# A change to a kernel

A Trainium2 kernel in raw Bass. Each change is traced through the code before it is run; then its result is given, and at the end why.

## The inputs

From the reference program:

~~~python
D_MODEL = 1024
BATCH = 1
SEQ = 256
DEPTH = 2
DEC_BATCH = 8
DEC_SEQ = 16
PAST_LEN = 512
CHUNK = 64
N_A = max(1, DEPTH // 2)
N_B = DEPTH - N_A
EPS = 1e-6
D_FF = 2816
PLE_DIM = 256
SSM_EXPAND = 2
D_INNER = SSM_EXPAND * D_MODEL
SSM_HEAD_DIM = 64
SSM_HEADS = D_INNER // SSM_HEAD_DIM
SSM_GROUPS = 4
SSM_HPG = SSM_HEADS // SSM_GROUPS
D_STATE = 128
CONV_W = 4
GN = SSM_GROUPS * D_STATE
CONV_DIM = D_INNER + 2 * GN
IN_A = D_INNER + CONV_DIM + SSM_HEADS
SSD_CHUNK = CHUNK
MLA_HEADS = 16
Q_LORA = 512
KV_LORA = 256
QK_NOPE = 64
QK_ROPE = 32
V_HEAD = 64
ROPE_BASE = 10000.0
ATTN_SCALE = (QK_NOPE + QK_ROPE) ** -0.5
Q_BLOCK = 128
kernel_name = 'yoco_ssd_mla_macaron_stream_step'
~~~

The reference program's inputs, by name, type and shape:

~~~text
x_prompt: float32 [1, 256, 1024]
x_sample: float32 [8, 16, 1024]
p_prompt: float32 [2, 1, 256, 256]
p_sample: float32 [2, 8, 16, 256]
state_conv: float32 [1, 8, 3, 3072]
state_ssm: float32 [1, 8, 32, 64, 128]
cache_kv_latent: float32 [8, 512, 256]
cache_k_rope: float32 [8, 512, 32]
ln_ffn1: float32 [2, 1024]
w1_gate: float32 [2, 1024, 2816]
w1_up: float32 [2, 1024, 2816]
w1_down: float32 [2, 2816, 1024]
ln_mix: float32 [2, 1024]
ln_ffn2: float32 [2, 1024]
w2_gate: float32 [2, 1024, 2816]
w2_up: float32 [2, 1024, 2816]
w2_down: float32 [2, 2816, 1024]
ln_ple: float32 [2, 1024]
w_ple_in: float32 [2, 256, 1024]
w_ple_gate: float32 [2, 1024, 1024]
a_in_proj: float32 [1, 1024, 5152]
a_conv_w: float32 [1, 4, 3072]
a_conv_b: float32 [1, 3072]
a_dt_bias: float32 [1, 32]
a_A_log: float32 [1, 32]
a_D: float32 [1, 32]
a_norm: float32 [1, 2048]
a_out_proj: float32 [1, 2048, 1024]
ln_kv: float32 [1024]
w_kv_a: float32 [1024, 288]
kv_norm: float32 [256]
kr_norm: float32 [32]
w_kv_b: float32 [256, 2048]
k_norm: float32 [64]
b_w_dq: float32 [1, 1024, 512]
b_q_norm: float32 [1, 512]
b_w_q_b: float32 [1, 512, 1536]
b_qn_nope: float32 [1, 64]
b_qn_rope: float32 [1, 32]
b_w_o: float32 [1, 1024, 1024]
~~~

## The kernel

This version passes the check below. Parts that the changes do not touch are left out, as marked.

~~~python
import concourse.bass as bass
from concourse import mybir
from contextlib import ExitStack
import numpy as np
F32 = mybir.dt.float32
F32R = mybir.dt.float32r
ALU = mybir.AluOpType
ACT = mybir.ActivationFunctionType
AX = mybir.AxisListType
P = 128
D_MODEL = 1024
SEQ, STREAMS, STEPS = 256, 8, 16
TOK = SEQ + STREAMS * STEPS
TT = TOK // P
KD = D_MODEL // P
# ... lines 16 to 18 left out
D_INNER = 2048
HEADS, HD, GROUPS, N = 32, 64, 4, 128
HPG = HEADS // GROUPS
CONV_W = 4
CONV_DIM = D_INNER + 2 * GROUPS * N
KC = CONV_DIM // P
PAST = 512
MH, NOPE, ROPE, VH = 16, 64, 32, 64
QD = NOPE + ROPE
Q_LORA, KV_LORA = 512, 256
SCALE = (NOPE + ROPE) ** -0.5
EPS = 1e-6
SLOTS = 4
# ... lines 32 to 36 left out
BASE, WIDTH = {}, []
for _name, _n in STAGES:
    BASE[_name] = len(WIDTH)
    for _b in range(_n):
        WIDTH.append(DN_TILES[_b % 3] * P if _name[:2] == "dn" else
# ... lines 42 to 47 stand in the diff
        last = g == GROUPS - 1
        order += [("in", g, 0), ("in", g, 1), ("out", g - 1, 0), ("in", g, 2), ("out", g - 1, 1), ("in", g, 3), ("in", g, 4)]
        order += [] if last else [("out", g - 1, 2)]
# ... lines 51 to 55 left out
def build(nc, T):
    ctx = ExitStack()
    with ctx:
        def sb(name, shape, dt=F32, c=ctx):
            return c.enter_context(nc.sbuf_tensor(name, shape, dt))
        def sem(name):
            return ctx.enter_context(nc.semaphore(name))
# ... lines 63 to 70 left out
        ones = sb("ones", [P, P])
        std = sb("std", [P, TOK])
        rstd = sb("rstd", [P, 2, TOK])
        sqt = sb("sqt", [P, TOK])
        sqacc = sb("sqacc", [P, 2, TOK])
        rows = sb("rows", [P, 2, TT])
        bank = [ctx.enter_context(nc.psum_tensor(f"bank{i}", [P, 512], F32)) for i in range(8)]
        with ExitStack() as ffn:
            ah = sb("ah", [P, KF, TOK], F32R, ffn)
            al = sb("al", [P, KF, TOK], F32R, ffn)
            tg = sb("tg", [P, 2, TOK], F32, ffn)
            tu = sb("tu", [P, 2, TOK], F32, ffn)
        XPW = 3 + SEQ + STREAMS * (3 + STEPS)
        CW = XPW - 3
        SAMP0 = 3 + SEQ
        with ExitStack() as ssd:
            yh = sb("yh", [P, 4, TOK], F32R, ssd)
            yl = sb("yl", [P, 4, TOK], F32R, ssd)
            facc = sb("facc", [P, KD, TOK], F32, ssd)
            zs = sb("zs", [P, 4, TOK], F32, ssd)
            xsT = sb("xsT", [P, 4, TOK], F32, ssd)
            BC = sb("BC", [P, 2, TOK], F32, ssd)
            xdt = sb("xdt", [P, TT, 512], F32, ssd)
            xw = sb("xw", [P, TT, 512], F32, ssd)
            seg = sb("seg", [P, TT, 1024], F32, ssd)
            Gm = sb("Gm", [P, TOK], F32, ssd)
# ... lines 97 to 109 stand in the diff
            mask = sb("mask", [P, TT, P], F32, ssd)
            same = sb("same", [P, P], F32, ssd)
            ind = sb("ind", [P, STREAMS], F32, ssd)
            par = sb("par", [P, 2], F32, ssd)
            acsT = sb("acsT", [HEADS, TOK], F32, ssd)
            dtR = sb("dtR", [P, TT, HEADS], F32, ssd)
            aR = sb("aR", [P, TT, HEADS], F32, ssd)
            acs = sb("acs", [P, TT, HEADS], F32, ssd)
            toend = sb("toend", [P, TT, HEADS], F32, ssd)
# ... lines 119 to 124 stand in the diff
        with ExitStack() as ple:
            pin = sb("pin", [P, KD, TOK], F32, ple)
# ... lines 127 to 190 left out
        blk = sem("blk")
        x_ld = [sem(f"x_ld{i}") for i in range(2)]
# ... lines 193 to 195 left out
        h_new = sem("h_new")
        sq_done = sem("sq_done")
        sq_step = sem("sq_step")
        ms_ready = sem("ms_ready")
        std_ready = sem("std_ready")
# ... lines 201 to 211 left out
        c0_ready = sem("c0_ready")
        conv_ready = sem("conv_ready")
        conv_done = sem("conv_done")
        z_done = sem("z_done")
        dt_dve = sem("dt_dve")
        dt_act = sem("dt_act")
# ... lines 218 to 236 left out
        s1_store = sem("s1_store")
        s_ld = sem("s_ld")
        s_store = sem("s_store")
# ... lines 240 to 246 stand in the diff
        y_evac = sem("y_evac")
        y_ready = sem("y_ready")
        yh_ready = sem("yh_ready")
        yl_ready = sem("yl_ready")
        y_sq = sem("y_sq")
        f_evac = sem("f_evac")
        y_sum_ps = sem("y_sum_ps")
        y_std = sem("y_std")
# ... lines 255 to 333 left out
        out_st = sem("out_st")
        mask_ld = sem("mask_ld")
        block = ctx.enter_context(nc.Block())
        MIX, PI, PG, KV, DQ, QB, WO = (BASE[x] for x in ("mix", "pi0", "pg0", "kv", "dq", "qb", "wo"))
# ... lines 338 to 342 left out
        CRED = SLOTS
        IN_BANK = (6, 7, 1, 2, 6, 7, 6, 7, 6, 7)
        def in_block(g, b):
            return MIX + 1 + MIX_ORDER.index(("in", g, b))
# ... lines 347 to 366 stand in the diff
            return slice(t * w, (t + 1) * w)
        def bc(ap, shape, axis):
            return ap.unsqueeze(axis).broadcast_to(shape)
# ... lines 370 to 383 stand in the diff
                for r in range(SLOTS):
                    sp.wait_ge(lo_ready, i * SLOTS + (r - SLOTS + 1))
# ... lines 386 to 392 stand in the diff
                pool.wait_ge(sq_step, c[0])
            def squares(m):
                acc = sqacc[:, m % 2, :]
                for k in range(KD):
                    pool.wait_ge(h_new, 8 * m + k + 1)
                    if k == 0:
                        step(pool.tensor_tensor(acc, h[:, k, :], h[:, k, :], ALU.mult))
# ... lines 400 to 432 stand in the diff
                    pool.dma_start(acs_rows, acsT[:, :]).then_inc(const_ld, 16)
                    pool.wait_ge(const_ld, 176)
# ... lines 435 to 442 left out
                pool.dma_start(T["ssm_p"][g], S1[:, :]).then_inc(s1_store, 16)
# ... lines 444 to 446 left out
                        pool.dma_start(seg[:, t, :].rearrange("p (h l) -> p h l", h=HPG), acs_spread(g + 1, t)).then_inc(seg_ld[t], 16)
# ... lines 448 to 467 stand in the diff
            pool.dma_start(sinr[:], T["sin"]).then_inc(p_ld, 16)
            pool.memset(krow[:, :, :], 0.0).then_inc(filled, 1)
            squares(3)
            squares(4)
            pool.wait_ge(kv_done, TT)
            pool.dma_start(T["kvl"], ckv[:, :, :]).then_inc(out_st, 16)
            pool.dma_start(T["kr"], krow[:, :, NOPE:QD]).then_inc(out_st, 16)
            squares(5)
            pool.wait_ge(blk, CRED + DQ)
            pool.dma_start(qgr, T["qgr"]).then_inc(w_ld, 16)
            pool.dma_start(gr[:], T["gr"]).then_inc(w_ld, 16)
            pool.dma_start(gq[:, 0:2], T["gq"]).then_inc(w_ld, 16)
            pool.dma_start(wk[:], T["wk"]).then_inc(w_ld, 16)
            pool.dma_start(wv[:], T["wv"]).then_inc(w_ld, 16)
# ... lines 482 to 552 left out
        def _(act):
            A = nc.scalar.activation
            c = [0]
            def step(ins):
                c[0] += 1
                ins.then_inc(act_chain, 1)
                act.wait_ge(act_chain, c[0])
            def hi_split(n, i=0):
                if n >= NBLK:
                    return
                r = n % SLOTS
                act.wait_ge(raw_loaded[r], i * 16 + 16 * (n // SLOTS + 1))
                act.wait_ge(blk, i * SLOTS + (n + 1))
# ... lines 566 to 573 stand in the diff
            def gate_up(u, m=None):
                base = BASE[f"gu{u}"]
                def pair(i, n0, last=False):
                    for j in range(2):
# ... lines 578 to 580 left out
                        A(tg[:, j, :], tg[:, j, :], ACT.Silu).then_inc(sg_ready, 1)
# ... lines 582 to 584 left out
                        A(ah[:, i * 2 + (n0 // 2 + j), :], tu[:, j, :], ACT.Copy).then_inc(ah_ready, 1)
# ... lines 586 to 619 left out
            for r in range(AHEAD):
                act.wait_ge(raw_loaded[r], 16)
                A(whi[:, r, 0:WIDTH[r]], raw[:, r, 0:WIDTH[r]], ACT.Copy).then_inc(hi_ready, 1)
                if r == 0:
# ... lines 624 to 647 stand in the diff
                    act.wait_ge(in_evac, 10 * g + b + 1)
                    A(cy[:, s, 0:CW], xp[:, s, 0:CW], ACT.Identity, bias=cw[:, ch, CONV_W:CONV_W + 1],
                      scale=cw[:, ch, 0:1]).then_inc(c0_ready, 1)
                    A(cout[:, ch, 0:3], xp[:, s, SEQ:SEQ + 3], ACT.Copy)
                    A(cout[:, ch, 3:27].rearrange("p (s t) -> p s t", t=3), samp(xp[:, s, :])[:, :, STEPS:STEPS + 3],
                      ACT.Copy).then_inc(cout_ready, 1)
                if 1 <= b <= 6:
                    silu(g, b - 1)
            def out_proj(g, b):
                hi_split(out_block(g, b) + 3)
            def dt_exps():
                act.wait_ge(dt_dve, 1)
# ... lines 660 to 665 stand in the diff
                act.wait_ge(acs_ready, 1)
                A(toend[:], toend[:], ACT.Exp)
                A(eacs[:], acs[:], ACT.Exp)
                A(dec[:, 0:STREAMS, :], bank[5][:, 0:STREAMS * HEADS].rearrange("p (s h) -> p s h", h=HEADS), ACT.Exp)
                A(dec[:, STREAMS, :], bank[0][:, 128:160], ACT.Exp).then_inc(da_ready, 1)
# ... lines 671 to 676 left out
            def seg_exps(g):
                for t in range(TT):
                    A(seg[:, t, :], seg[:, t, :], ACT.Exp, scale=-1.0).then_inc(decay_ready, 1)
            def z_gate(g, i):
                act.wait_ge(in_evac, 10 * g + 7 + i)
                A(zs[:, i, :], zs[:, i, :], ACT.Silu).then_inc(z_done, 1)
# ... lines 683 to 699 stand in the diff
                in_proj(g, 3)
                if g:
                    seg_diff(g, 0)
                in_proj(g, 4)
                if g:
                    seg_diff(g, 1)
# ... lines 706 to 744 stand in the diff
            kx_hi(KD - 1)
            for b in range(3):
                hi_split(KV + b + 3)
            def token_std(m, x):
                act.wait_ge(rt_ps, x + 1)
                A(rows[:, x, :], bank[4][:, 0:TT], ACT.Sqrt, bias=EPS, scale=1.0 / D_MODEL).then_inc(row_std, 1)
            token_std(4, 0)
            norm_std(4)
            act.wait_ge(blk, CRED + PG + KD)
# ... lines 754 to 819 left out
            def key_evac(w):
                t, g = divmod(w, 2)
                act.wait_ge(key_turn_ps, w + 1)
                for x in range(2):
                    last = A(Kp[0:QD, 8 * g + 4 * x:8 * g + 4 * x + 4, tiles(t)],
# ... lines 825 to 917 left out
        def _(dve):
            V = nc.vector
            c = [0]
            def step(ins):
                c[0] += 1
                ins.then_inc(dve_chain, 1)
                dve.wait_ge(dve_chain, c[0])
            def lo_split(n, i=0):
                if n >= NBLK:
                    return
                r, w = n % SLOTS, WIDTH[n]
                dve.wait_ge(hi_ready, i * SLOTS + (n + 1))
                V.tensor_tensor(wlo[:, r, 0:w], raw[:, r, 0:w], whi[:, r, 0:w].bitcast(F32),
                                ALU.subtract).then_inc(lo_ready, 1)
            def norm_rstd(m):
                dve.wait_ge(std_ready, m + (m < 5))
                V.reciprocal(rstd[:, m % 2, :], std[:, :]).then_inc(rstd_ready, 1)
                dve.wait_ge(rstd_ready, m + (m < 5))
            def x_lo(m, k):
# ... lines 937 to 943 stand in the diff
                        n, fs = base + n0 + 2 * j, KF * u + n0 // 2 + j
                        dve.wait_ge(blk, i * SLOTS + (CRED + n + 2))
                        V.tensor_tensor(tg[:, j, :], bank[2 * j][:, 0:TOK], r, ALU.mult)
                        V.tensor_tensor(tu[:, j, :], bank[2 * j + 1][:, 0:TOK], r, ALU.mult).then_inc(gu_evac, 1)
                        lo_split(n + 4, i)
                        dve.wait_ge(sg_ready, i * 2 + (fs + 1))
                        V.tensor_tensor(tu[:, j, :], tg[:, j, :], tu[:, j, :], ALU.mult).then_inc(a_ready, 1)
                        if j == 0 or not last:
                            lo_split(n + 5, i)
                        dve.wait_ge(ah_ready, i * 2 + (fs + 1))
# ... lines 954 to 959 stand in the diff
                    pair(i, 0)
                pair(0, 2 * KF - 4, True)
            def down(u, m):
                for j in range(KD):
# ... lines 964 to 969 left out
                    dve.wait_ge(blk, CRED + n + 3)
                    V.scalar_tensor_tensor(out=h[:, j, :], in0=bank[j % 4][:, 0:TOK], scalar=0.5, in1=h[:, j, :],
                                           op0=ALU.mult, op1=ALU.add).then_inc(h_new, 1)
# ... lines 973 to 977 left out
            def ple_dve(l, m):
# ... lines 979 to 981 left out
                for j in range(KD):
# ... lines 983 to 989 left out
                    V.tensor_tensor(h[:, j, :], h[:, j, :], tp[:, j % 2, :], ALU.add).then_inc(h_new, 1)
                    if l == 0 and j:
                        kx_lo(j - 1)
            dve.sem_inc(gu_evac, 2)
            dve.sem_inc(blk, CRED)
            dve.wait_ge(x_ld[0], 32)
            dve.sem_inc(h_new, KD // 2)
            lo_split(0)
            for k in range(KD // 2):
                x_lo(0, k)
            dve.wait_ge(x_ld[1], 16)
            dve.sem_inc(h_new, KD // 2)
            for k in range(KD // 2, KD):
# ... lines 1003 to 1046 stand in the diff
                    V.tensor_scalar(dv[1], dv[0], dts[:, 0:1], None, ALU.add).then_inc(dt_dve, 1)
                if i == 0:
                    dve.wait_ge(dt_act, 1)
                    V.tensor_scalar(dv[4], dv[3], 1.0, None, ALU.add).then_inc(dt_dve, 1)
                    dve.wait_ge(dt_dve, 2)
                    step(V.reciprocal(dv[6], dv[4]))
                if i == 2:
# ... lines 1054 to 1056 left out
                    dve.wait_ge(dt_act, 2)
# ... lines 1058 to 1116 left out
            def state_add(g, r):
                dve.wait_ge(state_ps, 6 * g + 3 + r)
                for i in (2 * r, 2 * r + 1):
                    b = SORDER[i]
                    dve.wait_ge(s_dec, 8 * g + i + 1)
                    V.tensor_tensor(S[:, b, :], S[:, b, :], state_bank(g, i)[:, :], ALU.add).then_inc(state_ready, 1)
            def y_rows(g):
                dve.wait_ge(y_tile_ps, 3 * g + 3)
                for i in range(5):
                    if i < 4:
# ... lines 1127 to 1129 left out
                        dve.wait_ge(y_evac, 4 * g + i + 1)
                        V.tensor_tensor(zs[:, i, :], zs[:, i, :], xsT[:, i, :], ALU.mult).then_inc(y_ready, 1)
                    if i:
                        dve.wait_ge(yh_ready, 4 * g + i)
                        V.scalar_tensor_tensor(out=y_lo(g, i - 1), in0=zs[:, i - 1, :],
                                               scalar=ang[:, 4 * g + i - 1:4 * g + i], in1=y_hi(g, i - 1).bitcast(F32),
                                               op0=ALU.mult, op1=ALU.subtract).then_inc(yl_ready, 1)
            def out_proj(g, b):
                n = out_block(g, b)
                lo_split(n + 3)
                dve.wait_ge(blk, CRED + n + 1)
                for j in (2 * b, 2 * b + 1):
                    src = f_bank(g, j)[:, 0:TOK]
                    if g == 0:
# ... lines 1144 to 1182 stand in the diff
                    dve.wait_ge(da_ready, 1)
                for t in range(TT):
# ... lines 1185 to 1200 left out
                state_add(g, 0)
                state_add(g, 1)
                y_rows(g)
# ... lines 1204 to 1231 stand in the diff
            for b in range(3):
                lo_split(KV + b + 3)
# ... lines 1234 to 1238 left out
            dve.wait_ge(blk, CRED + KV + 3)
# ... lines 1240 to 1428 left out
        def _(pe):
            M = nc.tensor.matmul
# ... lines 1431 to 1437 left out
            def row_product(out, r, w0, w, xh_, xl_, first, last):
                M(out, xh_, whi[:, r, w0:w0 + w], start=first, stop=False)
                M(out, xh_, wlo[:, r, w0:w0 + w], start=False, stop=False)
                return M(out, xl_, whi[:, r, w0:w0 + w], start=False, stop=last)
            def weights(n, i=0):
# ... lines 1443 to 1449 stand in the diff
                def pair(i, first):
                    for j in range(2):
                        pe.wait_ge(gu_evac, i * 2 + (KF * u + j + 1))
                        for half in range(2):
                            n = base + 2 * j + half
                            weights(n, i)
                            if first and j == 0 and half == 0:
                                for k in range(KD):
                                    pe.wait_ge(xl_ready, 8 * m + k + 1)
                                    ins = product(bank[0][:, 0:TOK], n % SLOTS, k, k + 1, *X, k == 0, k == KD - 1)
# ... lines 1460 to 1466 stand in the diff
                    pair(i, False)
            def down(u, m):
                pe.wait_ge(gu_evac, 2 + KF * (u + 1))
                for j in range(KD):
                    k0 = 0
                    if j >= 4:
                        pe.wait_ge(h_new, 8 * m + j - 3)
                    for b, w in enumerate(DN_TILES):
# ... lines 1475 to 1478 left out
                        product(bank[j % 4][:, 0:TOK], n % SLOTS, 0, w, lambda k: ah[:, k0 + k, :],
                                lambda k: al[:, k0 + k, :], b == 0, b == 2).then_inc(blk, 1)
                        k0 += w
            def ple_pe(l, m):
                pe.wait_ge(pl_ready, l + 1)
                for i in range(2):
# ... lines 1485 to 1493 left out
                    ins.then_inc(blk, 1)
# ... lines 1495 to 1498 left out
                for j in range(KD):
# ... lines 1500 to 1503 left out
                    if j >= 4:
# ... lines 1505 to 1510 stand in the diff
            for k in range(KD):
                pe.wait_ge(xl_ready, 8 + k + 1)
                ins = product(bank[4][:, 0:TOK], MIX % SLOTS, k, k + 1, *X, k == 0, k == KD - 1)
            ins.then_inc(blk, 1)
            norm_sum(1)
            def in_proj(g, b):
                n = in_block(g, b)
                weights(n)
                if b >= 4:
                    pe.wait_ge(in_evac, 10 * g + b - 3 if b < 6 else 10 * g + b - 1)
                elif g and b >= 2:
                    pe.wait_ge(y_evac, 4 * (g - 1) + b)
                elif g:
                    pe.wait_ge(in_evac, 10 * g - 1 + b)
                product(bank[IN_BANK[b]][:, 0:TOK], n % SLOTS, 0, KD, *X, True, True).then_inc(blk, 1)
            def out_proj(g, b):
                n = out_block(g, b)
                weights(n)
                for x in range(2):
                    j = 2 * b + x
# ... lines 1531 to 1538 stand in the diff
                        if j == 0:
                            pe.wait_ge(yl_ready, 4 * g + k + 1)
                        ins = product(f_bank(g, j)[:, 0:TOK], n % SLOTS, 4 * x + k, 4 * x + k + 1,
                                      lambda k: y_hi(g, k % 4), lambda k: y_lo(g, k % 4), k == 0, k == 3)
                ins.then_inc(blk, 1)
# ... lines 1544 to 1551 left out
            def decay_sums():
                pe.wait_ge(dtR_ready, 1)
                for t in range(TT):
                    M(bank[0][:, 32 * t:32 * t + 32], mask[:, t, :], aR[:, t, :], start=True, stop=True)
                    M(bank[0][:, 96 + 32 * t:128 + 32 * t], ones[:, :] if t < 2 else same[:, :], aR[:, t, :],
                      start=True, stop=True)
                for t in range(TT):
                    M(bank[4][0:HEADS, tiles(t)], aR[:, t, :], mask[:, t, :], start=True, stop=True)
                M(bank[5][:, 0:STREAMS * HEADS], ones[:, :], am.rearrange("p s h -> p (s h)"), start=True,
                  stop=True).then_inc(ac_ps, 1)
# ... lines 1562 to 1596 left out
            def y_tile(g, t):
                pe.wait_ge(decay_cb_ready, 3 * g + t + 1)
                if t == 0:
                    pe.wait_ge(xw_ready, 3 * g + 3)
                    pe.wait_ge(yo_ready, 2 * g + 1)
                else:
                    pe.wait_ge(yo_ready, 2 * g + 2)
                for i in range(4):
                    if t:
                        M(bank[i][:, tiles(t)], yoff[:, t - 1, tiles(i)], ident[:, :], start=True, stop=False,
                          skip_group_check=True)
                    for e in range(2):
                        hh = 2 * i + e
                        ins = M(bank[i][HD * e:HD * e + HD, tiles(t)], xdt[:, t, hh * HD:hh * HD + HD],
                                seg[:, t, tiles(hh)], start=t == 0, stop=True, skip_group_check=True)
                ins.then_inc(y_tile_ps, 1)
            def sample_states(g, r):
                if r == 0:
                    pe.wait_ge(yo_ready, 2 * g + 2)
# ... lines 1616 to 1626 stand in the diff
                    rows32 = slice(32 * j, 32 * j + 32)
                    ins = M(state_bank(g, i)[:, :], Bm[rows32, e, :], xw[rows32, 2, :], start=True, stop=True)
                ins.then_inc(state_ps, 1)
            for g in range(GROUPS):
                last = g == GROUPS - 1
# ... lines 1632 to 1642 left out
                in_proj(g, 4)
                if g == 0:
                    dt_turn()
# ... lines 1646 to 1656 stand in the diff
                in_proj(g, 8)
                old_state(g)
                if g:
                    y_tile(g, 0)
# ... lines 1661 to 1682 stand in the diff
            def token_rows(m):
                pe.wait_ge(sq_done, m + 1)
# ... lines 1685 to 1793 left out
            def past_expand(w):
# ... lines 1795 to 1799 left out
                for k in range(2):
                    ch, cl = cTh[:, b % 2, k, tiles(st)], cTl[:, b % 2, k, tiles(st)]
                    half = slice(512 * g, 512 * g + 512)
# ... lines 1803 to 1917 left out
def kernel(**inp):
    import concourse.bacc as bacc
    from concourse.bass_utils import run_bass_kernel_spmd
    A = {k: np.asarray(v) for k, v in inp.items()}
    f32 = np.float32
    stream = np.zeros((NBLK, P, 1024), f32)
    def put(stage, blocks, first=0):
# ... lines 1925 to 2007 left out
    T = {}
    sent = {}
    for name, a in arr.items():
        sent[f"in_{name}"] = np.ascontiguousarray(a)
        T[name] = nc.dram_tensor(f"in_{name}", a.shape, F32, kind="ExternalInput").ap()
    for name, shape in outs.items():
        T[name] = nc.dram_tensor(f"out_{name}", shape, F32, kind="ExternalOutput").ap()
# ... lines 2015 to 2020 left out
    conv = got["conv"].transpose(2, 1, 0).reshape(27, CONV_DIM)
# ... lines 2022 to 2029 left out
~~~

## The check

Each version is built for the chip and then run in the instruction-level simulator with its race detector on. The run must end, and the outputs must be finite and agree with the reference within bounds. A version can fail by a data race, a semaphore race, a deadlock, NaN or inf, wrong values, a read of memory that it has not written, or a refusal by the build. The simulator fills memory that was never written with NaN and refuses most reads of bytes that still belong to an earlier tile.

## Change 1, to the kernel above

~~~diff
--- before.py
+++ after.py
@@ -42,6 +42,7 @@
                      (864, 864, 576)[_b] if _name == "kv" else 2 * 384 if _name == "qb" else 1024)
 NBLK = len(WIDTH)
 NORMS = 8
+WARM = 20
 def mix_order():
     order = [("in", 0, b) for b in range(10)]
     for g in range(1, GROUPS):
@@ -97,13 +98,10 @@
             Brow = sb("Brow", [P, TT, P], F32, ssd)
             Bm = sb("Bm", [P, 2, P], F32, ssd)
             Cm = sb("Cm", [P, STREAMS, 32], F32, ssd)
-            S = sb("S", [P, STREAMS, 512], F32, ssd)
-            S1 = sb("S1", [P, 512], F32, ssd)
             yoff = sb("yoff", [P, 2, 512], F32, ssd)
             xp = sb("xp", [P, 2, XPW + 1], F32, ssd)
             cy = sb("cy", [P, 2, XPW + 1], F32, ssd)
             cstate = sb("cstate", [P, KC, STREAMS * 3], F32, ssd)
-            cout = sb("cout", [P, KC, 3 + STREAMS * 3], F32, ssd)
             cw = sb("cw", [P, KC, CONV_W + 1], F32, ssd)
             dcol = sb("dcol", [P, 16], F32, ssd)
             ang = sb("ang", [P, 16], F32, ssd)
@@ -119,6 +117,9 @@
             eacs = sb("eacs", [P, TT, HEADS], F32, ssd)
             dec = sb("dec", [P, STREAMS + 1, HEADS], F32, ssd)
             dts = sb("dts", [HEADS, 2], F32, ssd)
+            S = sb("S", [P, STREAMS, 512], F32, ssd)
+            S1 = sb("S1", [P, 512], F32, ssd)
+            cout = sb("cout", [P, KC, 3 + STREAMS * 3], F32, ssd)
         am = Bm[:, :, :].rearrange("p a b -> p (a b)").rearrange("p (s h) -> p s h", s=STREAMS)
         dv = [seg[0:HEADS, i // 2, (i % 2) * TOK:(i % 2 + 1) * TOK] for i in range(4)] + \
              [xdt[0:HEADS, i, 0:TOK] for i in range(3)]
@@ -240,7 +241,6 @@
         y_old_ps = sem("y_old_ps")
         s_read = sem("s_read")
         s_dec = sem("s_dec")
-        conv_pool = sem("conv_pool")
         yo_ready = sem("yo_ready")
         y_tile_ps = sem("y_tile_ps")
         state_ready = sem("state_ready")
@@ -347,20 +347,18 @@
         def out_block(g, b):
             return MIX + 1 + MIX_ORDER.index(("out", g, b))
         def f_bank(g, j):
-            return bank[4 + (j % 4 if g == GROUPS - 1 or (g == GROUPS - 2 and j >= 4) else j % 2)]
+            return bank[j % 4 if g == GROUPS - 1 or (g == GROUPS - 2 and j >= 4) else 4 + j % 2]
         def state_bank(g, i):
             r = i // 2
-            if r < 2:
-                return bank[4 + i % 2 + (2 * r if g == GROUPS - 1 else 0)]
-            return bank[3 * (i % 2)] if r == 3 or g == GROUPS - 1 else bank[4 + i % 2]
+            if g == GROUPS - 1:
+                return bank[(4, 5, 6, 7, 4, 7, 5, 6)[i]]
+            return bank[3 * (i % 2) if r == 3 else 4 + i % 2]
+        NORM_BANK = (7, 3, 7, 7, 7, 7, 7, 7)
         def y_hi(g, k):
             return yh[:, k, :] if g < GROUPS - 1 else xh[:, 4 + k, :]
         def y_lo(g, k):
             return yl[:, k, :] if g < GROUPS - 1 else xl[:, 4 + k, :]
-        POOL_TILE = 2
         SORDER = [b for e in range(2) for b in range(e, STREAMS, 2)]
-        def convs_of_dve(g, b):
-            return 5 * g + b + (1 if b < POOL_TILE else 0)
         def channels(g, b):
             return 4 * g + b if b < 4 else 16 + 4 * (b - 4) + g
         def tiles(t, w=P):
@@ -370,14 +368,16 @@
         acs_rows = nc.dram_tensor("acs_rows", (HEADS, TOK), F32, kind="Internal").ap()
         def acs_spread(g, t):
             return bass.AP(acs_rows.tensor, HPG * g * TOK + t * P, [[0, P], [TOK, HPG], [1, P]])
+        def sq_in(k):
+            return (tg, tu, rstd)[k // 2][:, k % 2, :] if k < 6 else sqt[:, :] if k == 6 else sqacc[:, 1, :]
         def samp(t):
             return t[:, SAMP0:XPW].rearrange("p (s t) -> p s t", s=STREAMS)
         @block.sync
         def _(sp):
+            sp.dma_start(h[:, 0:4, :], T["x"][:, 0:4, :]).then_inc(x_ld[0], 16)
             sp.dma_start(gains[:, :, :], T["gains"]).then_inc(x_ld[0], 16)
             sp.dma_start(raw[:, 0, :], T["stream"][0]).then_inc(raw_loaded[0], 16)
-            for x in range(2):
-                sp.dma_start(h[:, 4 * x:4 * x + 4, :], T["x"][:, 4 * x:4 * x + 4, :]).then_inc(x_ld[x], 16)
+            sp.dma_start(h[:, 4:8, :], T["x"][:, 4:8, :]).then_inc(x_ld[1], 16)
             for r in range(1, SLOTS):
                 sp.dma_start(raw[:, r, :], T["stream"][r]).then_inc(raw_loaded[r], 16)
             with sp.Fori(1, NBLK // SLOTS) as i:
@@ -386,7 +386,7 @@
                     sp.dma_start(raw[:, r, :], T["stream"][i * SLOTS + r]).then_inc(raw_loaded[r], 16)
         @block.gpsimd
         def _(pool):
-            c = [0]
+            c = [KD]
             def step(ins):
                 c[0] += 1
                 ins.then_inc(sq_step, 1)
@@ -400,33 +400,18 @@
                     else:
                         step(pool.tensor_tensor(sqt[:, :], h[:, k, :], h[:, k, :], ALU.mult))
                         step(pool.tensor_tensor(acc, acc, sqt[:, :], ALU.add))
-                if m == 2:
-                    pool.wait_ge(s_store, 16 * GROUPS)
-                    pool.wait_ge(s1_store, 16 * GROUPS)
-                    pool.wait_ge(out_st, 16)
                 pool.sem_inc(sq_done, 1)
             pool.memset(ones[:, :], 1.0).then_inc(filled, 1)
             pool.memset(xp[:, :, :], 0.0).then_inc(filled, 1)
-            squares(0)
             pool.dma_start(ident[:, :], T["ident"]).then_inc(const_ld, 16)
             for t, name in ((cstate, "cstate"), (cw, "cw"), (dcol, "dcol"), (ang, "ang"), (mask, "mask"),
                             (same, "same"), (ind, "ind"), (par, "par"), (dts, "dts")):
                 pool.dma_start(t[:], T[name]).then_inc(const_ld, 16)
             squares(1)
+            c[0] += KD
             pool.wait_ge(blk, CRED + MIX)
             pool.dma_start(S[:, :, :], T["ssm"][0]).then_inc(s_ld, 16)
             pool.memset(Cm[:, :, :], 0.0).then_inc(filled, 1)
-            def conv(g):
-                pool.wait_ge(c0_ready, 6 * g + POOL_TILE + 1)
-                for k in range(1, CONV_W):
-                    step(pool.tensor_scalar(yoff[:, 0, 0:CW], xp[:, 0, k:k + CW], cw[:, channels(g, POOL_TILE), k:k + 1], None,
-                                            ALU.mult))
-                    ins = pool.tensor_tensor(cy[:, 0, 0:CW], cy[:, 0, 0:CW], yoff[:, 0, 0:CW], ALU.add)
-                    if k < CONV_W - 1:
-                        step(ins)
-                    else:
-                        ins.then_inc(conv_pool, 1)
-            conv(0)
             for g in range(GROUPS):
                 if g == 0:
                     pool.wait_ge(da_ready, 1)
@@ -448,20 +433,14 @@
                 pool.wait_ge(state_ready, 8 * g + 8)
                 pool.dma_start(T["ssm_s"][g], S[:, :, :]).then_inc(s_store, 16)
                 if g < GROUPS - 1:
-                    conv(g + 1)
                     pool.wait_ge(s_store, 16 * (g + 1))
                     pool.dma_start(S[:, :, :], T["ssm"][g + 1]).then_inc(s_ld, 16)
-                    for i in range(4):
-                        pool.wait_ge(yl_ready, 4 * g + i + 1)
-                        if g == 0 and i == 0:
-                            step(pool.tensor_tensor(sqacc[:, 0, :], zs[:, i, :], zs[:, i, :], ALU.mult))
-                        else:
-                            step(pool.tensor_tensor(sqt[:, :], zs[:, i, :], zs[:, i, :], ALU.mult))
-                            step(pool.tensor_tensor(sqacc[:, 0, :], sqacc[:, 0, :], sqt[:, :], ALU.add))
-                        pool.sem_inc(y_sq, 1)
             pool.wait_ge(cout_ready, KC)
             pool.dma_start(T["conv"], cout[:, :, :]).then_inc(out_st, 16)
-            squares(2)
+            pool.wait_ge(s_store, 16 * GROUPS)
+            pool.wait_ge(s1_store, 16 * GROUPS)
+            pool.wait_ge(out_st, 16)
+            pool.wait_ge(sq_done, 3)
             pool.dma_start(praw, T["p"][0]).then_inc(p_ld, 16)
             pool.dma_start(kvg, T["kvg"]).then_inc(p_ld, 16)
             pool.dma_start(cosr[:], T["cos"]).then_inc(p_ld, 16)
@@ -566,8 +545,9 @@
                 w = WIDTH[n]
                 A(whi[:, r, 0:w], raw[:, r, 0:w], ACT.Copy).then_inc(hi_ready, 1)
             def norm_std(m):
+                act.preload_act_table(ACT.Sqrt)
                 act.wait_ge(ms_ready, m + (m < 5))
-                A(std[:, :], bank[3 if m == 1 else 7][:, 0:TOK], ACT.Sqrt, bias=EPS, scale=1.0 / D_MODEL).then_inc(std_ready, 1)
+                A(std[:, :], bank[NORM_BANK[m]][:, 0:TOK], ACT.Sqrt, bias=EPS, scale=1.0 / D_MODEL).then_inc(std_ready, 1)
             def x_hi(m, k):
                 act.wait_ge(h_new, 8 * m + k + 1)
                 A(xh[:, k, :], h[:, k, :], ACT.Copy, scale=gains[:, m, k:k + 1]).then_inc(xh_ready, 1)
@@ -624,24 +604,25 @@
                     act.wait_ge(x_ld[0], 32)
                     for k in range(KD):
                         x_hi(0, k)
+            for k in range(KD):
+                A(sq_in(k), h[:, k, :], ACT.Square).then_inc(sq_step, 1)
             gate_up(0, 0)
             down(0, 1)
             act.wait_ge(const_ld, 160)
+            hi_split(MIX + 3)
             norm_std(1)
-            hi_split(MIX + 3)
+            hi_split(MIX + 4)
             def silu(g, b):
                 s = b % 2
-                if b == POOL_TILE:
-                    act.wait_ge(conv_pool, g + 1)
-                else:
-                    act.wait_ge(conv_ready, convs_of_dve(g, b))
+                act.wait_ge(conv_ready, 6 * g + b + 1)
                 dst = xsT[:, b, :] if b < 4 else BC[:, b - 4, :]
                 A(dst[:, 0:SEQ], cy[:, s, 0:SEQ], ACT.Silu)
                 A(dst[:, SEQ:TOK].rearrange("p (s t) -> p s t", t=STEPS), samp(cy[:, s, :])[:, :, 0:STEPS],
                   ACT.Silu).then_inc(conv_done, 1)
             def in_proj(g, b):
                 s = b % 2
-                hi_split(in_block(g, b) + 3)
+                if g or b:
+                    hi_split(in_block(g, b) + 3)
                 if b < 6:
                     ch = channels(g, b)
                     step(A(samp(xp[:, s, :])[:, :, 0:3], cstate[:, ch, :].rearrange("p (s t) -> p s t", t=3), ACT.Copy))
@@ -660,6 +641,8 @@
                 step(A(dv[2], dv[1], ACT.Abs))
                 A(dts[:, 1:2], dts[:, 1:2], ACT.Exp)
                 A(dv[3], dv[2], ACT.Exp, scale=-1.0).then_inc(dt_act, 1)
+                act.wait_ge(dt_dve, 2)
+                A(dv[5], dv[4], ACT.Ln).then_inc(dt_act, 1)
             def decay_exps():
                 act.wait_ge(ac_ps, 1)
                 A(acsT[:, :], bank[4][0:HEADS, 0:TOK], ACT.Copy)
@@ -683,17 +666,21 @@
             def y_split(g, i):
                 act.wait_ge(y_ready, 4 * g + i + 1)
                 A(y_hi(g, i), zs[:, i, :], ACT.Copy, scale=ang[:, 4 * g + i:4 * g + i + 1]).then_inc(yh_ready, 1)
+            def y_squares(g):
+                for i in range(4):
+                    act.wait_ge(yl_ready, 4 * g + i + 1)
+                    A(zs[:, i, :], zs[:, i, :], ACT.Square).then_inc(y_sq, 1)
+            def x_square(k):
+                A(facc[:, k, :], h[:, k, :], ACT.Square).then_inc(sq_step, 1)
             for g in range(GROUPS):
                 last = g == GROUPS - 1
                 if g == 0:
                     dt_exps()
                 in_proj(g, 0)
                 in_proj(g, 1)
-                if g == 0:
-                    act.wait_ge(dt_dve, 2)
-                    A(dv[5], dv[4], ACT.Ln).then_inc(dt_act, 1)
-                else:
+                if g:
                     out_proj(g - 1, 0)
+                    y_squares(g - 1)
                 in_proj(g, 2)
                 if g:
                     out_proj(g - 1, 1)
@@ -706,39 +693,46 @@
                 if g and not last:
                     out_proj(g - 1, 2)
                 in_proj(g, 5)
-                if g:
+                if g == 0:
+                    decay_exps()
+                else:
                     seg_diff(g, 2)
                 if g and not last:
                     out_proj(g - 1, 3)
                 in_proj(g, 6)
-                if g == 0:
-                    decay_exps()
-                else:
+                if g:
                     seg_exps(g)
                 in_proj(g, 7)
                 in_proj(g, 8)
-                in_proj(g, 9)
                 if g == 0:
                     for t in range(TT):
                         seg_diff(g, t)
                     seg_exps(g)
+                in_proj(g, 9)
                 for i in range(4):
                     z_gate(g, i)
                 for i in range(4):
                     y_split(g, i)
-                    if last:
-                        A(xsT[:, i, :], zs[:, i, :], ACT.Square).then_inc(y_sq, 1)
-                        if i % 2:
-                            out_proj(g - 1, 2 + i // 2)
+                    if last and i % 2:
+                        out_proj(g - 1, 2 + i // 2)
+            y_squares(GROUPS - 1)
             out_proj(GROUPS - 1, 0)
+            act.preload_act_table(ACT.Sqrt)
             act.wait_ge(y_sum_ps, 1)
-            A(std[:, :], bank[1][:, 0:TOK], ACT.Sqrt, bias=EPS, scale=1.0 / D_INNER).then_inc(y_std, 1)
-            for b in range(1, 4):
-                out_proj(GROUPS - 1, b)
-            for k in range(KD):
-                if k == 4:
-                    act.wait_ge(blk, CRED + out_block(GROUPS - 1, 3) + 1)
+            A(std[:, :], bank[4][:, 0:TOK], ACT.Sqrt, bias=EPS, scale=1.0 / D_INNER).then_inc(y_std, 1)
+            out_proj(GROUPS - 1, 1)
+            x_hi(2, 0)
+            x_hi(2, 1)
+            out_proj(GROUPS - 1, 2)
+            x_hi(2, 2)
+            x_hi(2, 3)
+            out_proj(GROUPS - 1, 3)
+            act.wait_ge(blk, CRED + out_block(GROUPS - 1, 3) + 1)
+            for k in range(4, KD):
                 x_hi(2, k)
+                x_square(k - 4)
+            for k in range(4, KD):
+                x_square(k)
             gate_up(1, 2)
             down(1, 3)
             ple_act(0, 3)
@@ -937,7 +931,7 @@
                 dve.wait_ge(xh_ready, 8 * m + k + 1)
                 V.scalar_tensor_tensor(out=xl[:, k, :], in0=h[:, k, :], scalar=gains[:, m, k:k + 1],
                                        in1=xh[:, k, :].bitcast(F32), op0=ALU.mult, op1=ALU.subtract).then_inc(xl_ready, 1)
-            def gate_up(u, m):
+            def gate_up(u, m, norm_sums=None):
                 base, r = BASE[f"gu{u}"], rstd[:, m % 2, :]
                 def pair(i, n0, last=False):
                     for j in range(2):
@@ -954,6 +948,8 @@
                         f = i * 2 + (n0 // 2 + j)
                         V.tensor_tensor(al[:, f, :], tu[:, j, :], ah[:, f, :].bitcast(F32), ALU.subtract).then_inc(al_ready, 1)
                 lo_split(base + 3)
+                if norm_sums is not None:
+                    norm_sums()
                 if m != 4:
                     norm_rstd(m)
                 with dve.Fori(0, KF // 2 - 1) as i:
@@ -1003,44 +999,52 @@
                 x_lo(0, k)
             for r in range(1, AHEAD):
                 lo_split(r)
+            dve.wait_ge(sq_step, 2)
+            step(V.tensor_tensor(sqacc[:, 0, :], sq_in(0), sq_in(1), ALU.add))
+            for k in range(2, KD):
+                dve.wait_ge(sq_step, k + 1)
+                ins = V.tensor_tensor(sqacc[:, 0, :], sqacc[:, 0, :], sq_in(k), ALU.add)
+                if k < KD - 1:
+                    step(ins)
+                else:
+                    ins.then_inc(sq_done, 1)
             gate_up(0, 0)
             down(0, 1)
             dve.wait_ge(const_ld, 160)
+            lo_split(MIX + 3)
             norm_rstd(1)
             r = rstd[:, 1, :]
-            lo_split(MIX + 3)
+            lo_split(MIX + 4)
             dve.wait_ge(filled, 2)
-            def in_proj(g, b):
+            def evac(g, b):
                 n, s = in_block(g, b), b % 2
                 dve.wait_ge(blk, CRED + n + 1)
                 src = bank[IN_BANK[b]]
                 if b < 6:
-                    ch = channels(g, b)
-                    if b == POOL_TILE + 2:
-                        dve.wait_ge(conv_pool, g + 1)
-                    elif b >= 2:
-                        dve.wait_ge(conv_ready, convs_of_dve(g, b - 2))
-                    elif g:
-                        dve.wait_ge(conv_ready, convs_of_dve(g - 1, b + 4))
                     V.tensor_tensor(xp[:, s, 3:3 + SEQ], src[:, 0:SEQ], r[:, 0:SEQ], ALU.mult)
                     V.tensor_tensor(samp(xp[:, s, :])[:, :, 3:3 + STEPS],
                                     src[:, SEQ:TOK].rearrange("p (s t) -> p s t", t=STEPS),
                                     r[:, SEQ:TOK].rearrange("p (s t) -> p s t", t=STEPS), ALU.mult).then_inc(in_evac, 1)
-                    lo_split(n + 3)
-                    if b != POOL_TILE:
-                        dve.wait_ge(c0_ready, 6 * g + b + 1)
-                        for k in range(1, CONV_W):
-                            ins = V.scalar_tensor_tensor(out=cy[:, s, 0:CW], in0=xp[:, s, k:k + CW], scalar=cw[:, ch, k:k + 1],
-                                                         in1=cy[:, s, 0:CW], op0=ALU.mult, op1=ALU.add)
-                            if k < CONV_W - 1:
-                                step(ins)
-                            else:
-                                ins.then_inc(conv_ready, 1)
                 else:
                     if g:
                         dve.wait_ge(y_sq, 4 * g)
                     V.tensor_tensor(zs[:, b - 6, :], src[:, 0:TOK], r, ALU.mult).then_inc(in_evac, 1)
+                if g or b:
                     lo_split(n + 3)
+            def conv(g, b):
+                s, ch = b % 2, channels(g, b)
+                dve.wait_ge(c0_ready, 6 * g + b + 1)
+                for k in range(1, CONV_W):
+                    ins = V.scalar_tensor_tensor(out=cy[:, s, 0:CW], in0=xp[:, s, k:k + CW], scalar=cw[:, ch, k:k + 1],
+                                                 in1=cy[:, s, 0:CW], op0=ALU.mult, op1=ALU.add)
+                    if k < CONV_W - 1:
+                        step(ins)
+                    else:
+                        ins.then_inc(conv_ready, 1)
+            def in_proj(g, b):
+                evac(g, b)
+                if b < 6:
+                    conv(g, b)
             def dt_step(i):
                 if i < 0:
                     step(V.tensor_tensor(dv[0], bank[4][0:HEADS, 0:TOK], r[0:HEADS, :], ALU.mult))
@@ -1144,39 +1148,55 @@
                         V.tensor_copy(facc[:, j, :], src).then_inc(f_evac, 1)
                     else:
                         V.tensor_tensor(facc[:, j, :], facc[:, j, :], src, ALU.add).then_inc(f_evac, 1)
-            def residual(j):
-                dve.wait_ge(f_evac, 8 * (GROUPS - 1) + j + 1)
-                step(V.tensor_tensor(facc[:, j, :], facc[:, j, :], rstd[:, 0, :], ALU.mult))
-                V.tensor_tensor(h[:, j, :], h[:, j, :], facc[:, j, :], ALU.add).then_inc(h_new, 1)
-                if j:
-                    x_lo(2, j - 1)
+            def residual(b):
+                two = slice(2 * b, 2 * b + 2)
+                dve.wait_ge(f_evac, 8 * (GROUPS - 1) + 2 * b + 2)
+                step(V.tensor_tensor(facc[:, two, :], facc[:, two, :], bc(rstd[:, 0, :], (P, 2, TOK), 1), ALU.mult))
+                V.tensor_tensor(h[:, two, :], h[:, two, :], facc[:, two, :], ALU.add).then_inc(h_new, 2)
+            def y_square_sum(g):
+                for i in range(4):
+                    if g == 0 and i == 0:
+                        continue
+                    dve.wait_ge(y_sq, 4 * g + i + 1)
+                    if g == 0 and i == 1:
+                        ins = V.tensor_tensor(sqacc[:, 0, :], zs[:, 0, :], zs[:, 1, :], ALU.add)
+                    else:
+                        ins = V.tensor_tensor(sqacc[:, 0, :], sqacc[:, 0, :], zs[:, i, :], ALU.add)
+                    if g == GROUPS - 1 and i == 3:
+                        ins.then_inc(y_sq, 1)
+                    else:
+                        step(ins)
             dt_step(-1)
+            evac(0, 0)
+            dt_step(0)
+            evac(0, 1)
+            dt_step(2)
+            conv(0, 0)
+            conv(0, 1)
             for g in range(GROUPS):
                 last = g == GROUPS - 1
-                in_proj(g, 0)
-                if g == 0:
-                    dt_step(0)
-                in_proj(g, 1)
                 if g:
+                    in_proj(g, 0)
+                    in_proj(g, 1)
                     state_add(g - 1, 3)
                     out_proj(g - 1, 0)
                 in_proj(g, 2)
-                if g == 0:
-                    dt_step(2)
-                else:
+                if g:
                     out_proj(g - 1, 1)
                 in_proj(g, 3)
+                if g:
+                    y_square_sum(g - 1)
+                else:
+                    dt_step(4)
                 in_proj(g, 4)
                 if g == 0:
-                    dt_step(4)
+                    dt_step(6)
                 elif not last:
                     out_proj(g - 1, 2)
                 in_proj(g, 5)
                 if g and not last:
                     out_proj(g - 1, 3)
                 in_proj(g, 6)
-                if g == 0:
-                    dt_step(6)
                 b_rows(g)
                 g_mask(g)
                 if g == 0:
@@ -1204,28 +1224,38 @@
                 if not last:
                     state_add(g, 2)
             out_proj(GROUPS - 2, 2)
-            for i in range(4):
-                dve.wait_ge(y_sq, 4 * GROUPS - 3 + i)
-                ins = V.tensor_tensor(sqacc[:, 0, :], sqacc[:, 0, :], xsT[:, i, :], ALU.add)
-                if i < 3:
-                    step(ins)
-                else:
-                    ins.then_inc(y_sq, 1)
+            y_square_sum(GROUPS - 1)
+            state_add(GROUPS - 1, 2)
             out_proj(GROUPS - 2, 3)
-            state_add(GROUPS - 1, 2)
             out_proj(GROUPS - 1, 0)
             dve.wait_ge(y_std, 1)
             step(V.reciprocal(rstd[:, 0, :], std[:, :]))
-            for b in range(1, 4):
-                residual(2 * b - 2)
-                residual(2 * b - 1)
-                out_proj(GROUPS - 1, b)
-                if b == 1:
-                    state_add(GROUPS - 1, 3)
-            residual(6)
-            residual(7)
+            residual(0)
+            out_proj(GROUPS - 1, 1)
+            x_lo(2, 0)
+            x_lo(2, 1)
+            residual(1)
+            out_proj(GROUPS - 1, 2)
+            x_lo(2, 2)
+            x_lo(2, 3)
+            residual(2)
+            out_proj(GROUPS - 1, 3)
+            residual(3)
+            for k in range(4, KD - 1):
+                x_lo(2, k)
             x_lo(2, KD - 1)
-            gate_up(1, 2)
+            def norm_square_sum():
+                dve.wait_ge(sq_step, 3 * KD + 1)
+                step(V.tensor_tensor(sqacc[:, 0, :], facc[:, 0, :], facc[:, 1, :], ALU.add))
+                for k in range(2, KD):
+                    dve.wait_ge(sq_step, 3 * KD + k)
+                    ins = V.tensor_tensor(sqacc[:, 0, :], sqacc[:, 0, :], facc[:, k, :], ALU.add)
+                    if k < KD - 1:
+                        step(ins)
+                    else:
+                        ins.then_inc(sq_done, 1)
+                state_add(GROUPS - 1, 3)
+            gate_up(1, 2, norm_square_sum)
             down(1, 3)
             ple_dve(0, 3)
             kx_lo(KD - 1)
@@ -1443,7 +1473,7 @@
                 pe.wait_ge(lo_ready, i * SLOTS + (n + 1))
             def norm_sum(m):
                 pe.wait_ge(sq_done, m + 1)
-                M(bank[3 if m == 1 else 7][:, 0:TOK], ones[:, :], sqacc[:, m % 2, :], start=True, stop=True).then_inc(ms_ready, 1)
+                M(bank[NORM_BANK[m]][:, 0:TOK], ones[:, :], sqacc[:, m % 2, :], start=True, stop=True).then_inc(ms_ready, 1)
             X = (lambda k: xh[:, k, :], lambda k: xl[:, k, :])
             def gate_up(u, m):
                 base = BASE[f"gu{u}"]
@@ -1460,7 +1490,7 @@
                             else:
                                 ins = product(bank[2 * j + half][:, 0:TOK], n % SLOTS, 0, KD, *X, True, True)
                             ins.then_inc(blk, 1)
-                            if first and (j, half) == ((1, 0) if m == 0 else (0, 1)) and m != 4:
+                            if first and (j, half) == (0, 1) and m != 4:
                                 norm_sum(m)
                 pair(0, True)
                 with pe.Fori(1, KF // 2) as i:
@@ -1505,6 +1535,8 @@
                         pe.wait_ge(pg_evac, 8 * l + j - 3)
                     product(bank[PG_BANK[j % 4]][:, 0:TOK], n % SLOTS, 0, KD, *X, True, True).then_inc(blk, 1)
             pe.wait_ge(filled, 1)
+            for _ in range(WARM):
+                M(bank[6][:, 0:P], ones[:, :], ones[:, :], start=True, stop=True)
             gate_up(0, 0)
             down(0, 1)
             weights(MIX)
@@ -1531,8 +1563,7 @@
                     if b == 0 and g < GROUPS - 1:
                         pe.wait_ge(state_ready, 8 * g + 6)
                     elif g == GROUPS - 2 and b >= 2:
-                        pe.wait_ge(f_evac, 8 * g + 4)
-                        pe.wait_ge(state_ready, 8 * (g + 1) + 2 * b - 2)
+                        pe.wait_ge(y_evac, 4 * (g + 1) + j - 3)
                     else:
                         pe.wait_ge(f_evac, 8 * g + j - (3 if g == GROUPS - 1 else 1))
                     for k in range(4):
@@ -1616,11 +1647,11 @@
                     pe.wait_ge(s1_ready, 2 * g + 2)
                 elif r == 1 and g == GROUPS - 1:
                     pe.wait_ge(in_evac, 10 * GROUPS)
-                elif r == 2 and g == GROUPS - 1:
-                    pe.wait_ge(y_evac, 4 * GROUPS)
+                elif g == GROUPS - 1:
+                    pe.wait_ge(state_ready, 8 * g + 4)
+                elif r < 3:
+                    pe.wait_ge(state_ready, 8 * g + 2 * r)
                 else:
-                    pe.wait_ge(state_ready, 8 * g + 2 * r)
-                if r == 3:
                     pe.wait_ge(y_evac, 4 * g + 4)
                 for i in (2 * r, 2 * r + 1):
                     j, e = i % 4, i // 4
@@ -1646,11 +1677,11 @@
                 elif not last:
                     out_proj(g - 1, 2)
                 in_proj(g, 5)
-                if g and not last:
+                if g == 0:
+                    decay_sums()
+                elif not last:
                     out_proj(g - 1, 3)
                 in_proj(g, 6)
-                if g == 0:
-                    decay_sums()
                 turns(g)
                 in_proj(g, 7)
                 first_states(g)
@@ -1661,22 +1692,28 @@
                 in_proj(g, 9)
                 if g == 0:
                     y_tile(g, 0)
-                y_tile(g, 1)
-                sample_states(g, 0)
-                y_tile(g, 2)
-                sample_states(g, 1)
+                if last:
+                    sample_states(g, 0)
+                    y_tile(g, 1)
+                    sample_states(g, 1)
+                    y_tile(g, 2)
+                    sample_states(g, 2)
+                    sample_states(g, 3)
+                else:
+                    y_tile(g, 1)
+                    sample_states(g, 0)
+                    y_tile(g, 2)
+                    sample_states(g, 1)
             out_proj(GROUPS - 2, 2)
             out_proj(GROUPS - 2, 3)
-            pe.wait_ge(y_evac, 4 * GROUPS)
+            out_proj(GROUPS - 1, 0)
+            pe.wait_ge(state_ready, 8 * GROUPS - 2)
             pe.wait_ge(y_sq, 4 * GROUPS + 1)
-            M(bank[1][:, 0:TOK], ones[:, :], sqacc[:, 0, :], start=True, stop=True).then_inc(y_sum_ps, 1)
-            sample_states(GROUPS - 1, 2)
-            out_proj(GROUPS - 1, 0)
+            M(bank[4][:, 0:TOK], ones[:, :], sqacc[:, 0, :], start=True, stop=True).then_inc(y_sum_ps, 1)
             out_proj(GROUPS - 1, 1)
-            sample_states(GROUPS - 1, 3)
             out_proj(GROUPS - 1, 2)
             out_proj(GROUPS - 1, 3)
-            pe.wait_ge(state_ready, 8 * GROUPS)
+            pe.wait_ge(f_evac, 8 * GROUPS - 3)
             gate_up(1, 2)
             down(1, 3)
             ple_pe(0, 3)
~~~

### Trace

1. Hunks in order.
- Constant `WARM`.
- SSD layout: `S`, `S1`, `cout` go to the end, so `yoff`, `xp`, `cy` move down.
- Semaphore `conv_pool` dropped.
- `f_bank`, `state_bank` remapped; `NORM_BANK` is new and gives the same banks as before. `sq_in` spreads squares over tg, tu, rstd, sqt, `sqacc[:, 1]`. The SP load order changes.
- Pool: `squares(0)`, `squares(2)`, `conv` and the y squares go; `c` starts at KD and gains KD.
- ACT: squares for norms 0 and 2 and for y, table preloads, `hi_split(MIX + 4)`, the Ln in `dt_exps`, earlier `decay_exps`.
- DVE: sums of squares, `evac` split from `conv`, paired residuals, earlier dt steps.
- PE: warm matmuls, earlier `decay_sums`, reordered last-group states, y sum into bank 4.

2. Does `xp`, memset by Pool at the start, now lie under the FFN buffers? KF is 22, so ah and al take 33792 bytes each, tg and tu 3072 each: 73728 in all. The SSD sums are yh+yl 12288, facc to 24576, zs 30720, xsT 36864, BC 39936, xdt 46080, xw 52224, seg 64512, Gm 66048, Brow 67584, Bm 68608, Cm 69632, yoff 73728. `xp` starts exactly at 73728, past tu. The early memset and the constant loads into the SSD buffers, all behind it, do not touch tg, tu, ah or al. The total size is unchanged.

3. With `S`, `S1` and `cout` past the FFN area, gate_up(1) does not overwrite them while they are being stored. The removed waits in `squares(2)` reappear before `praw` is loaded: `s_store`, `s1_store`, `out_st`; a new wait for `sq_done` 3 joins them. The ple layout past `pin` is left out, so its overlap with `S` cannot be added up. The printed ple loads on Pool come after these waits.

4. `sq_step` by number. ACT adds 8 for norm 0, and DVE waits 2, then 3..8. Pool `squares(1)` makes 15 steps from c=8, ending at 23. Could Pool start before ACT's 8? Its first wait is `h_new` 9, which DVE gives after its own wait for 8. ACT's `x_square` brings 24..31; DVE waits 25 (two squares), then `3 * KD + k`, 26..31. Pool's `c[0] += KD` makes 31, so `squares(3)` first waits 32, after `sq_done` 3. `sq_done` is raised by DVE, Pool, DVE, each after the earlier one. The counts agree.

5. Norm-0 buffers: tg and tu are next written by DVE after `norm_rstd(0)`, which depends on the sum through PE and ACT. sqt and `sqacc[:, 1]` are next written by Pool after `h_new` 9. ACT reads h[4..7] after `x_hi` waited `h_new` 8, given after `x_ld[1]`. `x_ld[0]` still reaches 32 from two loads. That is ordered.

6. Was `squares(0)` the thing that put the xp memset before ACT's write to the sample heads? ACT now runs `dt_exps`, waiting `dt_dve` 1, before `in_proj(0, 0)`; DVE raises that after `dve.wait_ge(filled, 2)`. Closed by that wait.

7. Group 0 start, as a possible cycle. ACT splits MIX+3 and MIX+4 early, and DVE does the same; both skip at (0,0). DVE runs dt_step(-1), evac(0,0), dt_step(0) giving `dt_dve` 2; ACT waits that, does Ln (`dt_act` 2), then in_proj(0,0), and in_proj(0,1) splits MIX+5. DVE evac(0,1) raises `in_evac` 2 before its lo_split of MIX+5. dt_step(2) waits `dt_act` 2, then conv(0,0) and conv(0,1) wait `c0_ready` 1 and 2, both issued before silu(0,0) waits `conv_ready` 1. No cycle.

8. `evac` lost its `conv_ready` waits. For b=2, xp slot 0 is overwritten after conv(0,0) read it on the same DVE; conv(0,1) sits between with two `step` waits on later DVE instructions. The queue is strict FIFO, and those waits see later completions. What of ACT's `cout` read of the slot? DVE's lo_split inside evac(b-1) waits a `hi_ready` that ACT issues after `cout` of b-2. Ordered too. `conv_ready` is now 6 per group, and silu waits `6 * g + b + 1`.

9. dt_step(4) after in_proj(0,3) and dt_step(6) after in_proj(0,4): much of their bodies is left out. If they need `dt_turn` and `decay_sums`, PE in_proj(0,4) needs `in_evac` 1 and in_proj(0,5) needs 2, with weights split three blocks ahead, so PE reaches both. ACT's `decay_exps` follows.

10. y squares: ACT squares zs in place after `yl_ready`; DVE sums in group g+1 after in_proj 3, before evac 6 overwrites zs. `y_sq` goes to 16, then DVE makes 17, which PE awaits.

11. Last-group states use banks 4,5,6,7,4,7,5,6. r=1 waits `in_evac` 40, and r=2 and r=3 wait `state_ready` 28, covering i=0..3. PE order is s0, y1, s1, y2, s2, s3; DVE does state_add 0 and 1 before y_rows, so 28 arrives. The y sum in bank 4 waits 30, which state_add(3,2) gives after i=4 left bank 4. For earlier groups r=3 keeps only `y_evac`, which frees banks 0 and 3.

12. f banks: f(2,4..7) sit in banks 0..3 and wait `y_evac` 13..16, one per bank. f(3,0) waits `f_evac` 21, which is f(2,4); f(3,4) waits 25. gate_up(1,2) waits only 29, so is bank 1 overwritten while f(3,5) is unread? Bank 0 is covered by 29. Before bank 1, PE waits `xl_ready` to 24, and x_lo(2,7) follows residual(3), which waits `f_evac` 32. Closed there.

13. The tail as a cycle: residual(0) gives `h_new` 18, ACT x_hi(2,0) and (2,1), then out_proj(3,2) splits; DVE does x_lo, residual(1), out_proj(3,2). xh[4..7] hold group 3's y, and ACT waits the last out block before overwriting them. facc is squared into only after `h_new` shows residual read it. `norm_sum(2)` uses bank 7, emptied by state_add(3,2); state_add(3,3) reads banks 5 and 6, and nothing printed writes those meanwhile.

14. Operands: the warm matmul is fp32 into 128 columns of bank 6 after `filled` 1, and in_proj(0,0) later restarts that bank. The paired residual broadcasts rstd with `bc`, inputs all in SBUF. On `preload_act_table` the Trainium skill does not say whether the builder has it; it names no data operand.

15. Weighing: no fault was followed to a failure. The riskiest new access is gate_up(1,2) writing banks 1 to 3 after only `f_evac` 29, closed by the `xl_ready` waits behind residual(3). Remaining doubt lies in left-out dt and ple lines. The forecast is a pass.

Verdict before the run: it passes the check (chance of passing: 82 in 100).

### Result

The version passed the check. It also gave the right result on a Trainium2 chip.

## Why change 1 passed

A near version failed with a data race:

~~~text
PsumBankConflict: PSUM bank conflict (core 0): PE WRITE(bank5) and the earlier DVE READ(bank5) both use PSUM bank 5, partitions 0-31, and nothing orders them: the earlier instruction is DVE instruction #624 and engine PE is only synchronized with DVE instructions through #623.
Prior Instruction I-4181 : DVE TensorTensor wait:S[s_dec]>=31 out=[dt.float32@S_set+2560:[[4096, 128], [1, 512]]] in=[dt.float32@S_set+2560:[[4096, 128], [1, 512]], dt.float32@bank5_set:[[512, 128], [1, 512]]] op=AluOpType.add  update:S[state_ready]++1
[cut]
~~~

From that version to this one:

~~~diff
--- before.py
+++ after.py
@@ -354,5 +354,5 @@
                 return bank[(4, 5, 6, 7, 4, 7, 5, 6)[i]]
             return bank[3 * (i % 2) if r == 3 else 4 + i % 2]
-        NORM_BANK = (7, 3, 5, 7, 7, 7, 7, 7)
+        NORM_BANK = (7, 3, 7, 7, 7, 7, 7, 7)
         def y_hi(g, k):
             return yh[:, k, :] if g < GROUPS - 1 else xh[:, 4 + k, :]
~~~

The tightest spot is bank reuse as gate_up(1, 2) begins. DVE runs `norm_square_sum` there: it raises `sq_done` to 3 and only afterwards calls `state_add(GROUPS - 1, 3)`, which reads banks 5 and 6. PE issues `norm_sum(2)` after waiting for `sq_done` 3, so nothing orders that matmul after the later bank reads.

`NORM_BANK = (7, 3, 7, 7, 7, 7, 7, 7)` keeps it right. In the last group bank 7 holds states i = 3 and i = 5. Both are read by state_add 1 and 2, and PE has waited for `state_ready` 30 (`8 * GROUPS - 2`) before the y sum.

The near version had 5 as the third entry of that tuple, the one `norm_sum(2)` uses. Its message names a DVE read of bank 5 with `s_dec` >= 31, which is 8·3 + 6 + 1, so i = 6. The S offset 2560 is 5·512, and `SORDER[6]` is 5. The PE write is cut from the message; the one line that differs changes the bank of only one printed PE write, `norm_sum(2)`. PE was ordered only through DVE #623, likely the add that raises `sq_done`, while the read is #624.

The rule that two engines on one bank and quadrant must be ordered stands in the message and in the Trainium skill's PSUM page, which calls the overlap a hardware error. The near version on a chip: not run.

The trace in hindsight. The forecast was right. Step 13 decided it: norm_sum(2) takes bank 7 while state_add(3, 3) still reads banks 5 and 6. Step 11 supplies the wait for `state_ready` 30 that frees bank 7. Step 15 ranked another access as riskiest, banks 1 to 3 in gate_up(1, 2); its closing line also holds. 

Steps 3 and 9 rested partly on left-out lines, the ple layout and the dt bodies; step 2 used KF = 22, whose definition is left out but follows from `D_FF = 2816`. The result settles that the build accepts `preload_act_table`, and that the simulated run met no fault in the dt order or the ple overlap.

To carry over. When PSUM banks are remapped and a bank's reader is moved behind the semaphore increment that releases a matmul, check that this matmul's bank is none that the moved reader still reads.
